# A change to a kernel

A Trainium2 kernel in raw Bass. Each change is traced through the code before it is run; then its result is given, and at the end why.

## The inputs

From the reference program:

~~~python
D_MODEL = 1024
BATCH = 1
SEQ = 256
DEPTH = 2
DEC_BATCH = 8
DEC_SEQ = 1
PAST_LEN = 1024
PAGE_SIZE = 128
BRANCH_W = D_MODEL // 2
HEAD_DIM = 64
ROPE_THETA = 500000.0
EPS = 1e-6
NEG = -1e30
FORCE = 1e9
Q_BLOCK = 128
HG_HEADS = 4
HG_K = BRANCH_W // HG_HEADS
HG_V = BRANCH_W // HG_HEADS
HG_CHUNK = 64
DSA_HEADS = BRANCH_W // HEAD_DIM
DSA_KV_HEADS = 2
IDX_HEADS = 8
IDX_DIM = 64
DSA_TOPK = 256
NSA_HEADS = BRANCH_W // HEAD_DIM
NSA_KV_HEADS = 2
CMP_BLOCK = 32
CMP_STRIDE = 16
CMP_HIDDEN = HEAD_DIM
SEL_BLOCK = 64
SEL_TOPN = 16
WINDOW = 512
DSA_KV_W = DSA_KV_HEADS * HEAD_DIM
NSA_KV_W = NSA_KV_HEADS * HEAD_DIM
IN_SPLITS = (
    HG_HEADS * HG_K, HG_HEADS * HG_K, HG_HEADS * HG_V, BRANCH_W,
    DSA_HEADS * HEAD_DIM, DSA_KV_W, DSA_KV_W, IDX_HEADS * IDX_DIM, IDX_DIM, IDX_HEADS, BRANCH_W,
    NSA_HEADS * HEAD_DIM, NSA_KV_W, NSA_KV_W, NSA_KV_W, NSA_KV_W, NSA_KV_W, NSA_KV_W, NSA_HEADS * 3, BRANCH_W,
    D_MODEL, D_MODEL, D_MODEL,
)
def setup_inputs(seed: int = 0) -> dict:
    key = jax.random.key(seed)
    ks = jax.random.split(key, 20)
    nrm = lambda k, shape, scale: scale * jax.random.normal(k, shape, jnp.float32)
    n_pages = PAST_LEN // PAGE_SIZE
    n_used = DEC_BATCH * n_pages
    n_phys = n_used + (n_used + 3) // 4
    page_table = jax.random.permutation(ks[2], n_phys)[:n_used].reshape(DEC_BATCH, n_pages).astype(jnp.int32)
    wc = min(WINDOW, PAST_LEN)
    return {
        'x_prompt': nrm(ks[0], (BATCH, SEQ, D_MODEL), 1.0),
        'x_sample': nrm(ks[1], (DEC_BATCH, DEC_SEQ, D_MODEL), 1.0),
        'cache_kv': nrm(ks[3], (DEPTH, n_phys, PAGE_SIZE, CACHE_W), 1.0),
        'page_table': page_table,
        'state_win': nrm(ks[4], (DEPTH, DEC_BATCH, wc, WIN_W), 1.0),
        'state_hgrn': nrm(ks[5], (DEPTH, DEC_BATCH, HG_HEADS, HG_K, HG_V), 0.3),
        'norm_g': 1.0 + nrm(ks[6], (DEPTH, D_MODEL), 0.02),
        'w_in': nrm(ks[7], (DEPTH, D_MODEL, IN_COLS), D_MODEL ** -0.5),
        'hgrn_lb_logits': nrm(ks[8], (DEPTH, HG_HEADS * HG_K), 0.5),
        'hgrn_onorm_g': 1.0 + nrm(ks[9], (DEPTH, HG_HEADS * HG_V), 0.02),
        'dsa_qk_norm_g': 1.0 + nrm(ks[10], (DEPTH, 2, HEAD_DIM), 0.02),
        'dsa_idx_k_norm_g': 1.0 + nrm(ks[11], (DEPTH, IDX_DIM), 0.02),
        'nsa_qk_norm_g': 1.0 + nrm(ks[12], (DEPTH, 4, HEAD_DIM), 0.02),
        'nsa_cmp_pe': nrm(ks[13], (DEPTH, 2, CMP_BLOCK, HEAD_DIM), 0.1),
        'nsa_cmp_w1': nrm(ks[14], (DEPTH, 2, CMP_BLOCK * HEAD_DIM, CMP_HIDDEN), (CMP_BLOCK * HEAD_DIM) ** -0.5),
        'nsa_cmp_b1': nrm(ks[15], (DEPTH, 2, CMP_HIDDEN), 0.01),
        'nsa_cmp_w2': nrm(ks[16], (DEPTH, 2, CMP_HIDDEN, HEAD_DIM), CMP_HIDDEN ** -0.5),
        'w_branch': nrm(ks[17], (DEPTH, 3, BRANCH_W, D_MODEL), BRANCH_W ** -0.5),
        'w_out': nrm(ks[18], (DEPTH, D_MODEL, D_MODEL), D_MODEL ** -0.5),
    }
def setup_inputs(seed=0):
    import zlib
    import numpy as np
    out = dict(_drawn_inputs(seed))
    spreads = {}
    factors = {'hgrn_onorm_g': 5.776,
     'dsa_qk_norm_g': 7.088,
     'dsa_idx_k_norm_g': 6.094,
     'nsa_qk_norm_g': 4.405,
     'nsa_cmp_pe': 5.228,
     'nsa_cmp_b1': 43.758}
    for name, (base, spread) in spreads.items():
        noise = np.random.default_rng([zlib.crc32(name.encode()), seed]).standard_normal(out[name].shape)
        drawn = base * np.exp(spread * noise) if base else spread * noise
        out[name] = jnp.asarray(drawn.astype(out[name].dtype))
    for name, factor in factors.items():
        out[name] = (out[name] * factor).astype(out[name].dtype)
    return out
~~~

## The kernel

This version passes the check below. Parts that the changes do not touch are left out, as marked.

~~~python
import numpy as np
import concourse.bass as bass
from concourse import mybir
from contextlib import ExitStack
F32 = mybir.dt.float32
I32 = mybir.dt.int32
ALU = mybir.AluOpType
ACT = mybir.ActivationFunctionType
AXX = mybir.AxisListType.X
D = 1024
LP = 256
NS = 8
LT = LP + NS
# ... lines 14 to 20 left out
KD = D // 128
# ... lines 22 to 32 left out
ROWS = NS * NH
# ... lines 34 to 41 left out
Z_IQ, Z_DQ, Z_NQ, Z_IK, Z_DK, Z_NCK, Z_NSK, Z_NWK, Z_NCV, Z_IW, Z_NBG, Z_HF, Z_HQ = (
# ... lines 43 to 106 left out
LAST_IN_SLOT = {SLOT_AT[_n][0]: _n for _n in STREAM}
CONST = {}
# ... lines 109 to 115 stand in the diff
NCONST = _off
NFIRST = 4 * 128
def constants():
    c = {n: np.zeros((128, w), np.float32) for n, (_, w) in CONST.items()}
    p = np.arange(128)
    c["ident"][:] = np.eye(128)
    c["head_ones"][:] = (p[:, None] // HD == p[None, :] // HD) / HD
    c["ones"][:] = 1
# ... lines 124 to 128 left out
    pos = np.concatenate([np.arange(LP), np.full(NS, PAST)]).astype(np.float32)
    inv = np.float32(500000.0) ** (-np.arange(half, dtype=np.float32) / half)
    ang = (pos[None, :] * inv[:, None]).astype(np.float32).astype(np.float64)
    c["cos"][:] = 1
    for b in (0, HD):
        for r in (0, half):
            c["cos"][b + r:b + r + half] = np.cos(ang)
            c["sin"][b + r:b + r + half] = np.sin(ang)
# ... lines 137 to 142 left out
    q, k = p[:, None], np.arange(LP)[None, :]
    c["causal"][:, :128] = np.where(k[:, :128] <= q, 0, NEG)
    c["causal"][:, 128:] = np.where(k <= q + 128, 0, NEG)
    end = np.arange(NCP) * CS + CB - 1
    for i in range(2):
        ok = end[None, :] <= q + 128 * i
        c["cmp_add"][:, i * NCP:(i + 1) * NCP] = np.where(ok, 0, NEG)
# ... lines 150 to 155 stand in the diff
                               - np.maximum(cs[:, None], ss[None, :]), 0, None) / CB
    c["group_sum"][:] = p[:, None] % ROWS // 4 == np.arange(ROWS)[None, :] // 4
    forced = np.isin(np.arange(NSEL), (0, NSEL - 2, NSEL - 1))
    c["not_forced"][:] = ~forced
    c["forced"][:] = forced * FORCE
    c["order"][:] = np.arange(NSEL) + 1
    return np.concatenate([c[n] for n in CONST], axis=1)
def branch_gate_rows():
    m = np.zeros((24, 3, 4, 128), np.float32)
# ... lines 165 to 168 left out
def hybrid_step(nc, x_prompt, x_sample, cache_kv, page_table, state_win, state_hgrn, norm_g, w_in,
# ... lines 170 to 173 left out
    with ctx:
# ... lines 175 to 181 left out
        hT = sb("hT", [128, KD, LT])
# ... lines 183 to 206 left out
        pt = sb("pt", [1, NS * NPG], I32)
        st = sb("st", [128, 64])
# ... lines 209 to 215 stand in the diff
            assert off + n <= ARENA, (off, shape)
            v = arena[0:rows, off:off + n]
            if len(shape) == 2:
                v = v.rearrange("p (a b) -> p a b", a=shape[0])
            if len(shape) == 3:
                v = v.rearrange("p (a b c) -> p a b c", a=shape[0], b=shape[1])
            if len(shape) == 4:
                v = v.rearrange("p (a b c d) -> p a b c d", a=shape[0], b=shape[1], c=shape[2])
            return v
# ... lines 225 to 236 stand in the diff
        acc = at(12960, 384)
        msk = at(13728, 384)
# ... lines 239 to 249 left out
        S = at(14112, NS, 4, 128)
        E_ = at(18208, 4, LP)
# ... lines 252 to 254 left out
        kT = at(23360, 4, LT)
        fT = at(24416, 4, LT)
# ... lines 257 to 299 left out
        def K(name, rows=128):
            o, w = CONST[name]
            return cst[0:rows, o:o + w]
        ident, head_ones, ones, rot = K("ident"), K("head_ones"), K("ones"), K("rot")
        lvl = K("levels").rearrange("p (l t) -> p l t", l=8).bitcast(I32)
        causal = K("causal")
        ps = ctx.enter_context(nc.psum_tensor("ps", [128, 8, 512], F32))
        all_steps = []
        class Steps:
            def __init__(self, name, steps, lead=0):
                self.sem, self.steps, self.done, self.lead = sem(name), list(steps), 0, lead
                self.n = len(self.steps)
                all_steps.append(self)
            def __call__(self, r, step):
                return r * self.n + (self.steps.index(step) + 1 + self.lead * self.n)
            def before(self, r, step):
                assert self.lead
                return r * self.n + (self.steps.index(step) + 1)
            def mark(self, step):
                assert self.steps[self.done % len(self.steps)] == step, (step, self.steps, self.done)
                self.done += 1
                return 1
# ... lines 322 to 335 left out
        proj_ready, proj_free = sem("proj_ready"), sem("proj_free")
# ... lines 337 to 343 left out
        grp_p = Steps("grp_p", ["rot iq", "ss k", "rot k", "ss dq", "rot dq", "ss nq", "rot nq"])
# ... lines 345 to 353 left out
        skey_p = Steps("skey_p", sum([[f"T {u}"] + [f"dot {u - 1}"] * (u > 0) for u in range(4)], []) + ["dot 3"], lead=1)
        skey_a = Steps("skey_a", [f"T {u}" for u in range(4)])
# ... lines 356 to 363 stand in the diff
        at_a = Steps("at_a", [f"e 0{t}{g}" for t, g in GH] + sum([[f"pt {a}{t}{g}" for t, g in GH] + [f"e {a + 1}{t}{g}" for t, g in GH] * (a < 2)
                                                                 for a in range(3)], []))
# ... lines 366 to 373 left out
        pg_a = Steps("pg_a", sum([[f"K {w}"] + [f"C {w}"] * (w % NU < 4) for w in range(NW)], []))
# ... lines 375 to 386 left out
        ga_v = Steps("ga_v", [f"b {a} {d}" for a in range(3) for d in range(KD)])
        block = ctx.enter_context(nc.Block())
# ... lines 389 to 394 stand in the diff
            return (row[:, t, 128:256], row[:, t, 704:832], wrow[:, t, 128:256])[a]
        def slab_view(name):
# ... lines 397 to 461 left out
        def _(sp):
# ... lines 463 to 466 left out
            def small_loads(l):
# ... lines 468 to 475 left out
                for i, (kv, c) in enumerate(((0, 0), (0, HD), (1, 0))):
                    sp.dma_start(w2[:, i, c:c + HD], nsa_cmp_w2[l, kv]).then_inc(small_in, 16)
            sp.wait_ge(init_done, 2)
            small_loads(0)
            for l in range(DEPTH):
                l1 = bass.ds(l, 1)
                def send(name):
# ... lines 483 to 486 left out
                    if at_ >= NSLOT:
                        old = STREAM[at_ - NSLOT]
                        if old in SLAB_OF:
                            sp.wait_ge(proj_ready, l * NJOB + LAST_JOB[old])
# ... lines 491 to 516 left out
                for h in range(4):
                    sp.dma_start(S[:, :, h, :], state_hgrn[l1, :, h].rearrange("a s k v -> k (a s) v")).then_inc(S_in, 16)
                for name in GATES[3:] + STREAM[len(SLABS):len(SLABS) + 3]:
                    send(name)
                for kv in range(2):
                    for k in range(2):
                        sp.dma_start(w1[:, kv, :, k * HD:k * HD + HD],
                                     nsa_cmp_w1[l, kv].rearrange("(k t q) c -> k q t c", k=2, t=ST)[k]).then_inc(w1_in, 16)
# ... lines 525 to 550 left out
            sp.wait_ge(y_out, 80)
        @block.gpsimd
        def _(pool):
# ... lines 554 to 559 stand in the diff
            for l in range(DEPTH):
                l1 = bass.ds(l, 1)
                one = lambda ap: ap.rearrange("a t c -> (a t) c")
# ... lines 563 to 572 left out
                pool.dma_start(one(s_win[l1, :, WIN - 1, :]), wrow[0:NS, 2, :]).then_inc(rows_out, 16)
                pool.dma_start(s_win[l1, :, 0:WIN - 1, :].rearrange("a s w c -> (a s) w c"),
# ... lines 575 to 581 stand in the diff
                        for g, h in enumerate(halves):
                            nc.gpsimd.tensor_copy(XP[h2, kv, :, g * NPB:(g + 1) * NPB],
                                                  Z[h, z, 0:LP].rearrange("p (n t u) -> p t n u", t=ST, u=2)[:, :, :, u])
                        nc.gpsimd.tensor_copy(XP[h2, kv, :, 2 * NPB:], peT[h2, kv, :].rearrange("p (k t u) -> p t k u", t=ST, u=2)[:, :, :, u])
# ... lines 586 to 604 left out
        def _(pe):
# ... lines 606 to 621 left out
            for k in range(KD):
# ... lines 623 to 625 left out
                nc.tensor.transpose(ps[:, k, LP:LT], xsr[:, c], ident[0:NS, 0:NS]).then_inc(nx_p.sem, nx_p.mark(f"xT {k}"))
# ... lines 627 to 631 left out
            for l in range(DEPTH):
                def project(name, only=None):
# ... lines 634 to 637 left out
                    for j, job in enumerate(jobs):
                        if only not in (None, j):
                            continue
                        n = JOB_AT[name, j]
                        pe.wait_ge(proj_free, l * NJOB + (n + 1))
                        if is_T(job):
                            for k in range(KD):
                                if n == 0:
                                    pe.wait_ge(norm_v.sem, norm_v(l, f"hT {k}"))
                                last = mm(ps[0:job[3], n % 2, 0:LT], v[:, k, job[2]:job[2] + job[3]], hT[:, k, :], start=(k == 0), stop=(k == KD - 1))
                            last.then_inc(proj_ready, 1)
                        else:
                            o, width = job[2], job[3]
                            for t in range(2):
                                for k in range(KD):
                                    last = mm(ps[:, n % 2, t * 256:t * 256 + width], hT[:, k, t * 128:t * 128 + 128],
# ... lines 654 to 659 stand in the diff
                            last.then_inc(proj_ready, 1)
                def group(step):
# ... lines 662 to 665 left out
                    if kind == "ss":
# ... lines 667 to 671 left out
                        last.then_inc(grp_p.sem, grp_p.mark(f"ss {name}"))
# ... lines 673 to 675 left out
                    else:
                        jl = max(JOB_AT[nm, j] for nm in ("iq0", "iq1") for j in range(2))
                        pe.wait_ge(proj_free, l * NJOB + (jl + 3))
# ... lines 679 to 749 left out
                Zq = Z[:, Z_HQ:Z_HQ + 4, :]
                pe.wait_ge(hg_v.sem, hg_v(l, "f"))
# ... lines 752 to 755 left out
                last.then_inc(hg_p.sem, hg_p.mark("a diag"))
                for i in range(8):
                    pe.wait_ge(hg_v.sem, hg_v(l, f"m {i}"))
                    b = 4 if i % 2 == 0 else 2
                    m = M_[:, i % 2, :].rearrange("p (h t) -> p h t", h=4)
                    if i < 7:
                        pe.wait_ge(hg_v.sem, hg_v(l, f"a {i - 2}" if i >= 2 else "a diag"))
# ... lines 763 to 769 left out
                    last.then_inc(hg_p.sem, hg_p.mark(f"a {i}"))
                    project(*next(gates))
                project(*next(gates))
                pe.wait_ge(hg_v.sem, hg_v(l, "a 6"))
                pe.wait_ge(hg_a.sem, hg_a(l, "far"))
                pe.wait_ge(proj_free, l * NJOB + JOB_AT["hi1", 0] + 4)
                for h in range(4):
                    c = slice(h * 128, h * 128 + 128)
                    mm(ps[:, 6, c], HV[:, 0, c], AT[:, 0, h, :], start=True, stop=True)
                    mm(ps[:, 7, c], HV[:, 0, c], AT[:, 2, h, :], start=True, stop=False)
                    last = mm(ps[:, 7, c], HV[:, 1, c], AT[:, 1, h, :], start=False, stop=True)
                last.then_inc(hg_p.sem, hg_p.mark("o"))
                project(*next(gates))
                pe.wait_ge(hg_v.sem, hg_v(l, "m 8"))
                kf = M_[:, 0, :].rearrange("p (h t) -> p h t", h=4)
                for t in range(2):
                    for h in range(4):
# ... lines 787 to 793 stand in the diff
                kft = M_[:, 1, :].rearrange("p (t c) -> p t c", t=2)
                for h in range(4):
                    c = slice(h * 128, h * 128 + 128)
                    mm(ps[:, 4, c], kft[:, 0, c], HV[:, 0, c], start=True, stop=False)
# ... lines 798 to 835 stand in the diff
                        for g, r in enumerate(halves):
                            q = Z[r, zq + j, t * 128:t * 128 + 128]
                            if t == 0:
                                last = mm(ps[:, g, j * 128:j * 128 + 128], q, Z[r, zk, 0:128], start=True, stop=True)
# ... lines 840 to 847 stand in the diff
                        for g in range(2):
                            pe.wait_ge(at_v.sem, at_v(l, f"n {a}{t}{g}"))
                            x = SX[t][:, g, :].rearrange("p (j s) -> p j s", j=4)
                            for kb in range(t + 1):
                                for j in range(4):
                                    last = nc.tensor.transpose(ps[:, (g, 2 + 2 * g + kb)[t], j * 128:j * 128 + 128], x[:, j, kb * 128:kb * 128 + 128], ident)
                            last.then_inc(at_p.sem, at_p.mark(f"t {a}{t}{g}"))
                        pe.wait_ge(at_a.sem, at_a(l, f"pt {a}{t}1"))
                        if a < 2:
# ... lines 857 to 864 stand in the diff
                        last.then_inc(at_p.sem, at_p.mark(f"o {a}{t}"))
                pe.wait_ge(at_v.sem, at_v(l, "ev 21"))
                pe.wait_ge(windows, l + 1)
                pe.wait_ge(w1_in, l * 64 + 64)
                for kv in range(2):
                    for t in range(ST):
                        last = mm(ps[:, kv, 0:2 * NPB + 2], w1[:, kv, t, :], XP[:, kv, t, :], start=(t == 0), stop=(t == ST - 1))
                    last.then_inc(cp_p.sem, cp_p.mark(f"h {kv}"))
# ... lines 873 to 903 left out
                def page_scores(w):
                    s, j = w // NU, w % NU
                    pe.wait_ge(pg_a.sem, pg_a(l, f"K {w}"))
# ... lines 907 to 917 left out
                def compress(g, part):
                    kv = part // 2
# ... lines 920 to 932 left out
                for w in range(NW):
# ... lines 934 to 936 left out
                    if w >= 2:
                        pe.wait_ge(pg_a.sem, pg_a(l, f"K {w - 2}"))
# ... lines 939 to 983 left out
                nc.tensor.transpose(ps[0:NCS, 4, 0:ROWS], sc4[0:ROWS, 0:NCS], ident[0:ROWS, 0:ROWS]).then_inc(dc_p.sem, dc_p.mark("t cmp"))
                pe.wait_ge(dc_a.sem, dc_a(l, "t cmp"))
                mm(ps[halves[1], 3, 0:NSEL], PTc[0:NCS, :], K("cover", NCS), start=True, stop=True).then_inc(dc_p.sem, dc_p.mark("imp"))
# ... lines 987 to 998 left out
                nc.tensor.transpose(ps[0:NS, 4, 384:448], dr[0:ROWS, 32:32 + NS], ident[0:ROWS, 0:ROWS]).then_inc(dc_p.sem, dc_p.mark("PT"))
# ... lines 1000 to 1077 left out
        def _(act):
            A = nc.scalar.activation
            def copy(out, in_, scale=1.0):
                return A(out, in_, ACT.Copy, scale=scale)
# ... lines 1082 to 1084 left out
            act.sem_inc(proj_free, 2)
            for l in range(DEPTH):
                for k in range(KD):
                    act.wait_ge(nx_v.sem, nx_v(l, f"x {k}"))
                    A(SQX[:, k, :], xT[:, k, :], ACT.Square).then_inc(norm_a.sem, norm_a.mark(f"sq {k}"))
# ... lines 1090 to 1092 left out
                A(rstd, rstd, ACT.Exp, scale=-0.5).then_inc(norm_a.sem, norm_a.mark("rstd"))
                if l == 0:
                    act.wait_ge(lb_v, 1)
                    A(lbl[:, 0:DEPTH, :], lbl[:, 0:DEPTH, :], ACT.Exp).then_inc(lb_a, 1)
                def evacuate(name, only=None):
                    for j, job in enumerate(SLAB_OF[name][2]):
# ... lines 1099 to 1101 left out
                        act.wait_ge(proj_ready, l * NJOB + (n + 1))
                        src = ps[0:min(job[3], 128), n % 2, 0:LT]
                        if name[:2] == "hf":
                            A(fT[:, job[1] - Z_HF, :], src, ACT.Sigmoid)
                            A(kT[:, job[1] - Z_HF, :], src, ACT.Sigmoid, scale=-1.0).then_inc(proj_free, 1)
                            continue
                        if job[0] == "Y":
                            copy(Y[:, job[1] // 4, job[1] % 4, :], src).then_inc(proj_free, 1)
                            continue
                        if job[1] in SQUARES and job[0] == "T":
                            b, i, group = SQUARES[job[1]]
                            copy(Z[:, job[1], :], src)
                            A(SQ[b][:, i, :], src, ACT.Square).then_inc(proj_free, 1)
                            if job[1] == (Z_NWK if group == "k" else GROUPS[group][0] + 3):
                                act.drain().then_inc(grp_a.sem, grp_a.mark(f"sq {group}"))
                            continue
                        if job[0] == "T":
                            A(Z[0:job[3], job[1], :], src, ACT.Silu if name[:2] == "hq" else ACT.Copy).then_inc(proj_free, 1)
                            continue
                        dst = {"rows": row, "win": wrow, "hv": HV}[job[1]]
# ... lines 1122 to 1127 stand in the diff
                    act.wait_ge(grp_p.sem, grp_p(l, f"ss {name}"))
                    A(T1[:, 0:n, :], ps[:, 2:2 + n, 0:LT], ACT.Ln, bias=epsb[:, :])
                    act.drain()
                    A(T1[:, 0:n, :], T1[:, 0:n, :], ACT.Exp, scale=-0.5).then_inc(grp_a.sem, grp_a.mark(f"rs {name}"))
                for name in FRONT:
                    if name in SLAB_OF:
                        evacuate(name)
                    elif name[:2] == "ss":
# ... lines 1136 to 1149 left out
                copy(iwP, ps[:, 2, 0:2 * NH].rearrange("p (t h) -> p t h", t=2), IW_SCALE).then_inc(pidx_a.sem, pidx_a.mark("iw"))
# ... lines 1151 to 1154 left out
                for h in range(NH):
# ... lines 1156 to 1158 left out
                    A(RL[:, h % 2, :], ps[:, 4 + h % 2, 0:384], ACT.Relu).then_inc(pidx_a.sem, pidx_a.mark(f"relu {h}"))
# ... lines 1160 to 1171 left out
                act.drain().then_inc(hg_a.sem, hg_a.mark("gates"))
                evacuate("hi0")
                act.wait_ge(skey_p.sem, skey_p(l, "dot 3"))
                A(RI.rearrange("p (b c) -> p b c", b=2), ps[0:ROWS, 6:8, :], ACT.Relu).then_inc(sidx_a.sem, sidx_a.mark("relu"))
                evacuate("hi1")
                act.wait_ge(sidx_p.sem, sidx_p(l, "flat"))
                copy(work[:, 0:PAST].rearrange("p (b c) -> p b c", b=2), ps[0:NS, 2:4, :]).then_inc(sidx_a.sem, sidx_a.mark("flat"))
                gates = iter(GATE_JOBS)
                act.wait_ge(hg_v.sem, hg_v(l, "f"))
                A(D_, fT[:, :, 0:LP], ACT.Ln).then_inc(hg_a.sem, hg_a.mark("ln"))
                DE = (E_, D_)
                for i in range(9):
                    act.wait_ge(hg_v.sem, hg_v(l, f"d {i}"))
                    A(DE[i % 2], DE[i % 2], ACT.Exp).then_inc(hg_a.sem, hg_a.mark(f"e {i}"))
                    if i:
                        evacuate(*next(gates))
                act.wait_ge(hg_p.sem, hg_p(l, "a 7"))
                copy(AT[:, 2, :, :], ps[:, 6, :].rearrange("p (h t) -> p h t", h=4)).then_inc(hg_a.sem, hg_a.mark("far"))
                evacuate(*next(gates))
                act.wait_ge(hg_p.sem, hg_p(l, "o"))
                for t in range(2):
                    last = copy(HO[:, :, t * 128:t * 128 + 128], ps[:, 6 + t, :].rearrange("p (h t) -> p h t", h=4))
                last.then_inc(hg_a.sem, hg_a.mark("o"))
                evacuate(*next(gates))
# ... lines 1196 to 1202 stand in the diff
                evacuate(*next(gates))
# ... lines 1204 to 1217 stand in the diff
                    for t, g in GH:
                        act.wait_ge(at_v.sem, at_v(l, f"s {a}{t}{g}"))
                        x = SX[t][:, g, :].rearrange("p (j s) -> p j s", j=4)
                        c = 8 * t + 4 * g
                        for j in range(4):
                            A(x[:, j, :], x[:, j, :], ACT.Exp, bias=st[:, c + j:c + j + 1], accum_out=sa[:, c + j:c + j + 1])
                        act.drain().then_inc(at_a.sem, at_a.mark(f"e {a}{t}{g}"))
                exps(0)
                for a in range(3):
                    for t, g in GH:
# ... lines 1228 to 1235 left out
                        copy(PT[t][:, g, :].rearrange("p (b c) -> p b c", b=n), ps[:, b:b + n, :]).then_inc(at_a.sem, at_a.mark(f"pt {a}{t}{g}"))
                    if a < 2:
                        exps(a + 1)
                for kv in range(2):
                    act.wait_ge(cp_p.sem, cp_p(l, f"h {kv}"))
                    copy(hB[:, kv, :], ps[HD:128, kv, 0:2 * NPB + 2]).then_inc(cp_a.sem, cp_a.mark(f"hb {kv}"))
                silu_gates(slice(2, 3))
                for kv in range(2):
                    act.wait_ge(cp_v.sem, cp_v(l, f"sum {kv}"))
                    A(hidP[:, kv, :], hS[:, kv, 0:2 * NPB], ACT.Silu, bias=hbias[0:HD, kv:kv + 1]).then_inc(cp_a.sem, cp_a.mark(f"hid {kv}"))
                for kv in range(2):
                    act.wait_ge(cp_p.sem, cp_p(l, f"out {kv}"))
# ... lines 1248 to 1251 left out
                    last.then_inc(cp_a.sem, cp_a.mark(f"out {kv}"))
                act.wait_ge(cp_v.sem, cp_v(l, "s"))
                A(SC, SC, ACT.Exp).then_inc(cp_a.sem, cp_a.mark("e"))
                act.wait_ge(cp_p.sem, cp_p(l, "t"))
                copy(PTC[0:NCP].rearrange("p h t -> p (h t)").rearrange("p (b c) -> p b c", b=4), ps[0:NCP, 0:4, :]).then_inc(cp_a.sem, cp_a.mark("t"))
                A(nbs[0:24, :], Z[32:56, Z_IW, :], ACT.Exp, scale=-1.0).then_inc(cp_a.sem, cp_a.mark("nb"))
                def shift(g):
                    act.wait_ge(dc_p.sem, dc_p(l, f"h {g}"))
                    copy(hbd, ps[HD:128, 7, :].rearrange("p (x n) -> p x n", x=8)[:, :, 1:]).then_inc(dc_a.sem, dc_a.mark(f"hb {g}"))
# ... lines 1261 to 1265 left out
                def take_compressed(g):
                    act.wait_ge(dc_p.sem, dc_p(l, f"w {g}"))
                    copy(ckd[:, 2 * g:2 * g + 2, :].rearrange("p b n -> p (b n)"), ps[:, 7, 0:2 * NCS])
                    copy(CV[0:NCS, 2 * g:2 * g + 2, :].rearrange("p b n -> p (b n)"), ps[0:NCS, 7, 128:384]).then_inc(dc_a.sem, dc_a.mark(f"c {g}"))
                for w in range(NW):
# ... lines 1271 to 1274 left out
                    copy(KT[:, w % 2, :], ps[:, 3 + 2 * (w % 2), :]).then_inc(pg_a.sem, pg_a.mark(f"K {w}"))
# ... lines 1276 to 1298 left out
                copy(PTc[0:NCS, :], ps[0:NCS, 4, 0:ROWS]).then_inc(dc_a.sem, dc_a.mark("t cmp"))
# ... lines 1300 to 1309 left out
                for a in range(3):
                    for d in range(KD):
# ... lines 1312 to 1314 left out
                        A(sig[:, d, :], ps[:, 4 + d % 2, 0:LT], ACT.Sigmoid).then_inc(ga_a.sem, ga_a.mark(f"m {a} {d}"))
            for t in range(2):
                act.wait_ge(y_p.sem, y_p(0, f"y {4 * t + 3}"))
                copy(xr[:, 0, t * 512:t * 512 + 512], ps[:, 4 + t, :]).then_inc(y_a.sem, y_a.mark(f"y {t}"))
        @block.vector
        def _(ve):
            TT, TS, STT, TC = nc.vector.tensor_tensor, nc.vector.tensor_scalar, nc.vector.scalar_tensor_tensor, nc.vector.tensor_copy
# ... lines 1322 to 1340 left out
            def lower_bounds():
# ... lines 1342 to 1345 left out
                TT(lbl[:, 0:DEPTH, :], lbl[:, 0:DEPTH, :], st[:, 0:4].unsqueeze(1).to_broadcast([128, DEPTH, 4]), ALU.subtract).then_inc(lb_v, 1)
# ... lines 1347 to 1354 left out
            for l in range(DEPTH):
                ve.wait_ge(norm_a.sem, norm_a(l, "rstd"))
                for k in range(KD):
                    STT(hT[:, k, :], xT[:, k, :], gx[:, k:k + 1], rstd, ALU.mult, ALU.mult).then_inc(norm_v.sem, norm_v.mark(f"hT {k}"))
                if l == 0:
                    lower_bounds()
                for name in ("iq", "k", "dq", "nq"):
# ... lines 1362 to 1373 left out
                    TT(x, T1[:, 0:n, :], T2[:, 0:n, :], ALU.add).then_inc(grp_v.sem, grp_v.mark(f"zr {name}"))
# ... lines 1375 to 1424 left out
                ve.wait_ge(hg_a.sem, hg_a(l, "gates"))
# ... lines 1426 to 1429 left out
                ve.drain().then_inc(hg_v.sem, hg_v.mark("f"))
                ve.wait_ge(hg_a.sem, hg_a(l, "ln"))
                for h in range(4):
                    nc.vector.tensor_tensor_scan(cb[:, h, :], K("chunk_reset"), D_[:, h, :], 0.0, ALU.mult, ALU.add)
# ... lines 1434 to 1437 left out
                def decays(i):
# ... lines 1439 to 1468 left out
                    ve.drain().then_inc(hg_v.sem, hg_v.mark(f"d {i}"))
                def merge(i, banks, level):
                    ve.wait_ge(hg_p.sem, hg_p(l, "a diag" if i < 0 else f"a {i}"))
# ... lines 1472 to 1475 left out
                    ve.drain().then_inc(hg_v.sem, hg_v.mark("a diag" if i < 0 else f"a {i}"))
                decays(0)
                merge(-1, 2, 7)
                for i in range(9):
                    if i < 8:
                        decays(i + 1)
                    ve.wait_ge(hg_a.sem, hg_a(l, f"e {i}"))
# ... lines 1483 to 1490 left out
                    ve.drain().then_inc(hg_v.sem, hg_v.mark(f"m {i}"))
                    if 1 <= i <= 7:
                        merge(i - 1, 4 if (i - 1) % 2 == 0 else 2, i - 1)
                fq = FQ.rearrange("p h x -> p (h x)")
# ... lines 1495 to 1519 stand in the diff
                    for g in range(2):
                        x = SX[t][:, g, :].rearrange("p (j s) -> p j s", j=4)
                        c = 8 * t + 4 * g
                        if t == 0:
                            STT(x, ps[:, g, :].rearrange("p (j s) -> p j s", j=4), SCALE, m[:, 0:128].unsqueeze(1).to_broadcast([128, 4, 128]), ALU.mult, ALU.add)
                        else:
                            STT(x, ps[:, 2 + 2 * g:4 + 2 * g, :].rearrange("p c (j s) -> p (c j) s", j=2), SCALE, m[:, 128:384].unsqueeze(1).to_broadcast([128, 4, 256]), ALU.mult, ALU.add)
# ... lines 1527 to 1529 left out
                def out_of_psum(a, t):
                    ve.wait_ge(at_p.sem, at_p(l, f"o {a}{t}"))
                    o, c = ps[:, 6 + t, :].rearrange("p (j t) -> p j t", j=4), slice(t * 128, t * 128 + 128)
# ... lines 1533 to 1544 left out
                ve.wait_ge(hg_a.sem, hg_a(l, "rs"))
# ... lines 1546 to 1560 left out
                for kv in range(2):
                    ve.wait_ge(cp_a.sem, cp_a(l, f"hb {kv}"))
                    TT(hS[:, kv, 0:2 * NPB + 1], ps[0:HD, kv, 0:2 * NPB + 1], hB[:, kv, 1:2 * NPB + 2], ALU.add)
                    ve.drain()
                    TT(hbias[0:HD, kv:kv + 1], hS[:, kv, 2 * NPB:2 * NPB + 1], b1[0:HD, kv:kv + 1], ALU.add)\
                        .then_inc(cp_v.sem, cp_v.mark(f"sum {kv}"))
# ... lines 1567 to 1575 left out
                TT(scb, scb, st[:, 0:16].unsqueeze(2).to_broadcast([128, 16, NCP]), ALU.subtract).then_inc(cp_v.sem, cp_v.mark("s"))
# ... lines 1577 to 1616 left out
                def join(g):
                    ve.wait_ge(dc_a.sem, dc_a(l, f"hb {g}"))
                    TT(hsd, ps[0:HD, 7, :].rearrange("p (x n) -> p x n", x=8)[:, :, 0:NCS], hbd, ALU.add).then_inc(dc_v.sem, dc_v.mark(f"sum {g}"))
# ... lines 1620 to 1738 left out
                for d in range(KD):
                    ve.wait_ge(ga_p.sem, ga_p(l, f"o {d}"))
                    TT(xT[:, d, :], xT[:, d, :], ps[:, d % 4, 0:LT], ALU.add).then_inc(nx_v.sem, nx_v.mark(f"x {d}"))
# ... lines 1742 to 1778 left out
~~~

## The check

Each version is built for the chip and then run in the instruction-level simulator with its race detector on. The run must end, and the outputs must be finite and agree with the reference within bounds. A version can fail by a data race, a semaphore race, a deadlock, NaN or inf, wrong values, a read of memory that it has not written, or a refusal by the build. The simulator fills memory that was never written with NaN and refuses most reads of bytes that still belong to an earlier tile. The race detector takes semaphore waits and drains, with what follows from them, as order. Queue order serves between TensorE's matmuls and transposes, except in the row-tile case below; on another engine it does not order a compute instruction's write after an earlier compute instruction's read, whatever the distance. It also counts as data races, when nothing orders them, two engines on one PSUM bank and 32-partition quadrant, reads included; two matmuls from different row tiles of one tiling mode into one bank and quadrant; and two Pool instructions in which different Q7 cores both read or both write the same 16 partitions, the cores being counted from each operand's start partition. A wait on an engine's compute instruction covers its earlier compute instructions. Most reads of SBUF or PSUM bytes last written under another tensor's name are refused, padding included.

## Change 1, to the kernel above

~~~diff
--- before.py
+++ after.py
@@ -109,7 +109,7 @@
 _off = 0
 for _name, _w in (("ident", 128), ("head_ones", 128), ("ones", 128), ("rot", 128), ("cos", LT), ("sin", LT),
                   ("levels", 8 * 128), ("causal", 384), ("cmp_add", 2 * NCP), ("cmp_mul", 2 * NCP),
-                  ("chunk_reset", LP), ("seq_rows", ROWS), ("own_s", NS),
+                  ("chunk_reset", LP), ("seq_rows", ROWS), ("own_s", NS), ("own_32", NS),
                   ("cover", NSEL), ("group_sum", ROWS), ("not_forced", NSEL), ("forced", NSEL), ("order", NSEL)):
     CONST[_name] = (_off, _w)
     _off += _w
@@ -150,6 +150,7 @@
         c["cmp_mul"][:, i * NCP:(i + 1) * NCP] = ok
     c["chunk_reset"][:] = (np.arange(LP) % 64 != 0)
     c["seq_rows"][:NS] = np.arange(NS)[:, None] == np.arange(ROWS)[None, :] // NH
+    c["own_32"][:] = p[:, None] % 32 == np.arange(NS)[None, :]
     c["own_s"][:] = p[:, None] % ROWS // NH == np.arange(NS)[None, :]
     cs, ss = np.arange(NCS) * CS, np.arange(NSEL) * SB
     c["cover"][:NCS] = np.clip(np.minimum(cs[:, None] + CB, ss[None, :] + SB)
@@ -209,7 +210,7 @@
         spare = sb("spare", [128, 1])
         epsb = sb("epsb", [128, 1])
         sa = sb("sa", [128, 64])
-        ARENA = 30480
+        ARENA = 30472
         arena = sb("arena", [128, ARENA])
         def at(off, *shape, rows=128):
             n = int(np.prod(shape))
@@ -225,12 +226,9 @@
         Z = at(0, NZ, LT)
         row = at(7392, 3, CW)
         wrow = at(9888, 3, 2 * 128)
-        HK = at(12192, 512)[0:NS]
-        VD = tuple(at(o, NS, 128)[0:NS] for o in (12704, 18208, 19232, 12704))
+        HVs, HK, od, dqk, FQ = at(11680, 128), at(11808, 128), at(11936, 128), at(12064, NS), at(12192, 4, ROWS)
+        VD = at(18208, NS, 128)
         HSQ = at(26528, 4 * LT)
-        od = at(27584, 512)[0:NS]
-        FQ = at(28096, 4, ROWS)
-        dqk = at(28352, 4, NS)[0:NS]
         HO = at(25472, 4, LT)
         HV = at(10656, 3, BW)
         RL = at(12192, 2, 384)
@@ -356,8 +354,8 @@
         LV = list(range(9))
         hg_a = Steps("hg_a", ["gates", "ln"] + [f"e {i}" for i in LV] + ["far", "o", "kfT", "kd", "sfin", "od", "odT", "sq", "ln ss", "rs"])
         hg_v = Steps("hg_v", ["f", "d 0", "a diag"] + sum([[f"d {i + 1}"] * (i < 8) + [f"m {i}"]
-                     + [f"a {i - 1}"] * (1 <= i <= 7) for i in LV], []) + ["fq", "vd 0", "vd 1", "dqk", "vd 2", "sn 0", "vd 3", "sn 1", "sn 2", "sn 3"])
-        hg_p = Steps("hg_p", ["a diag"] + [f"a {i}" for i in range(8)] + ["o", "kfT", "kd", "sfin", "qk", "od", "kv 0", "odT", "kv 1", "kv 2", "ss", "kv 3"])
+                     + [f"a {i - 1}"] * (1 <= i <= 7) for i in LV], []) + ["fq", "vd", "dqk", "sn 0", "sn 1"])
+        hg_p = Steps("hg_p", ["a diag"] + [f"a {i}" for i in range(8)] + ["o", "kfT", "kd", "sfin", "qk", "od", "kv 0", "odT", "kv 1", "ss"])
         GH = [(t, g) for t in range(2) for g in range(2)]
         at_p = Steps("at_p", ["s 00", "s 01"] + sum([sum([[f"t {a}{t}{g}" for g in range(2)] + [f"s {a + 1}{t}"] * (a < 2) + [f"o {a}{t}"]
                                                          for t in range(2)], []) for a in range(3)], []))
@@ -389,6 +387,8 @@
         cosb = lambda n: K("cos").unsqueeze(1).to_broadcast([128, n, LT])
         sinb = lambda n: K("sin").unsqueeze(1).to_broadcast([128, n, LT])
         halves = (slice(0, HD), slice(HD, 128))
+        eight = [slice(32 * h, 32 * h + NS) for h in range(4)]
+        all4 = slice(0, 96 + NS)
         seq_cols = slice(LP, LT)
         attn = [(0, Z_DQ, Z_DK), (1, Z_NQ, Z_NSK), (2, Z_NQ, Z_NWK)]
         def values(a, t):
@@ -554,6 +554,7 @@
             nc.gpsimd.memset(w2[:, :, :], 0.0)
             nc.gpsimd.memset(QF[:, :, :], 0.0)
             nc.gpsimd.memset(QC[:, :, :], 0.0)
+            nc.gpsimd.memset(HVs, 0.0)
             pool.drain().then_inc(init_done, 1)
             pool.wait_ge(pages_in, 16)
             pages = page_numbers(pool, 1)
@@ -575,7 +576,7 @@
                                state_win[l1, :, 1:WIN, :].rearrange("a s w c -> (a s) w c")).then_inc(win_out, 16)
                 pool.wait_ge(hg_a.sem, hg_a(l, "sfin"))
                 pool.dma_start(p_hgrn[l1, 0].rearrange("a h k v -> k (a h) v"), cb[:, :, 0:128]).then_inc(hg_out, 16)
-                pool.wait_ge(hg_v.sem, hg_v(l, "sn 3"))
+                pool.wait_ge(hg_v.sem, hg_v(l, "sn 1"))
                 pool.dma_start(s_hgrn[l1].rearrange("a s h k v -> k (a s) h v"), S[:, :, :, :]).then_inc(hs_out, 16)
                 for u, h2 in enumerate(halves):
                     for kv, z in enumerate((Z_NCK, Z_NCV)):
@@ -654,6 +655,13 @@
                                               v[:, k, o:o + width], start=(k == 0), stop=(k == KD - 1))
                             last.then_inc(proj_ready, 1)
                             pe.wait_ge(proj_free, l * NJOB + (n + 2))
+                            if job[1] == "hv":
+                                for k in range(KD):
+                                    for i in range(2):
+                                        last = mm(ps[eight[job[4] // 128 + i], (n + 1) % 2, 0:128], hT[:, k, seq_cols],
+                                                  v[:, k, i * 128:i * 128 + 128], start=(k == 0), stop=(k == KD - 1))
+                                last.then_inc(proj_ready, 1)
+                                continue
                             for k in range(KD):
                                 last = mm(ps[0:NS, (n + 1) % 2, 0:width], hT[:, k, seq_cols], v[:, k, o:o + width],
                                           start=(k == 0), stop=(k == KD - 1))
@@ -787,7 +795,7 @@
                         last = nc.tensor.transpose(ps[:, 2 + t, h * 128:h * 128 + 128], kf[:, h, t * 128:t * 128 + 128], ident)
                 last.then_inc(hg_p.sem, hg_p.mark("kfT"))
                 for h in range(4):
-                    last = nc.tensor.transpose(ps[0:NS, 5, h * 128:h * 128 + 128], kT[:, h, seq_cols], ident)
+                    last = mm(ps[eight[h], 5, 0:128], kT[:, h, seq_cols], ident, start=True, stop=True)
                 last.then_inc(hg_p.sem, hg_p.mark("kd"))
                 project(*next(gates))
                 pe.wait_ge(hg_a.sem, hg_a(l, "kfT"))
@@ -798,38 +806,32 @@
                     last = mm(ps[:, 4, c], kft[:, 1, c], HV[:, 1, c], start=False, stop=True)
                 last.then_inc(hg_p.sem, hg_p.mark("sfin"))
                 for h in range(4):
-                    last = mm(ps[0:NS, 2, h * NS:(h + 1) * NS], Zq[:, h, seq_cols], kT[:, h, seq_cols], start=True, stop=True)
+                    last = mm(ps[eight[h], 2, 0:NS], Zq[:, h, seq_cols], kT[:, h, seq_cols], start=True, stop=True)
                 last.then_inc(hg_p.sem, hg_p.mark("qk"))
                 project(*next(gates))
                 pe.wait_ge(S_in, l * 64 + 64)
                 pe.wait_ge(hg_v.sem, hg_v(l, "dqk"))
                 pe.wait_ge(hg_a.sem, hg_a(l, "kd"))
+                for s in range(NS):
+                    for h in range(4):
+                        mm(ps[eight[h], 5, 128:256], FQ[:, h, s * NS:(s + 1) * NS], S[:, s, h, :], start=(s == 0), stop=False)
                 for h in range(4):
-                    c = slice(h * 128, h * 128 + 128)
-                    for s in range(NS):
-                        mm(ps[0:NS, 5, c], FQ[:, h, s * NS:(s + 1) * NS], S[:, s, h, :], start=(s == 0), stop=False)
-                    last = mm(ps[0:NS, 5, c], dqk[:, h, :], HV[0:NS, 2, c], start=False, stop=True)
+                    last = mm(ps[eight[h], 5, 128:256], dqk[eight[h], :], HVs[eight[h], :], start=False, stop=True)
                 last.then_inc(hg_p.sem, hg_p.mark("od"))
-                def outer(h):
-                    pe.wait_ge(hg_v.sem, hg_v(l, f"vd {h}" if h < 2 else f"sn {h - 2}"))
-                    if h > 1:
-                        pe.wait_ge(hg_v.sem, hg_v(l, f"vd {h}"))
-                    for i in range(2):
-                        last = mm(ps[:, (2, 6)[h % 2] + i, :], HK[:, h * 128:h * 128 + 128], VD[h][:, 4 * i:4 * i + 4, :], start=True, stop=True)
-                    last.then_inc(hg_p.sem, hg_p.mark(f"kv {h}"))
+                def outer(i):
+                    for h in range(4):
+                        last = mm(ps[:, (2, 3, 6, 7)[h], :], HK[eight[h], :], VD[eight[h], 4 * i:4 * i + 4, :], start=True, stop=True)
+                    last.then_inc(hg_p.sem, hg_p.mark(f"kv {i}"))
+                pe.wait_ge(hg_v.sem, hg_v(l, "vd"))
                 outer(0)
                 pe.wait_ge(hg_a.sem, hg_a(l, "od"))
-                for h in range(4):
-                    last = nc.tensor.transpose(ps[:, 4, h * NS:(h + 1) * NS], od[:, h * 128:h * 128 + 128], ident[0:NS, 0:NS])
-                last.then_inc(hg_p.sem, hg_p.mark("odT"))
+                nc.tensor.transpose(ps[:, 4, all4], od[all4], ident[all4, all4]).then_inc(hg_p.sem, hg_p.mark("odT"))
+                pe.wait_ge(hg_v.sem, hg_v(l, "sn 0"))
                 outer(1)
-                outer(2)
                 pe.wait_ge(hg_a.sem, hg_a(l, "sq"))
-                pe.wait_ge(hg_v.sem, hg_v(l, "sn 2"))
                 for i in range(3):
-                    last = mm(ps[:, 3 + i, 0:352], ones, HSQ[:, i * 352:(i + 1) * 352], start=True, stop=True)
+                    last = mm(ps[:, (4, 5, 1)[i], 0:352], ones, HSQ[:, i * 352:(i + 1) * 352], start=True, stop=True)
                 last.then_inc(hg_p.sem, hg_p.mark("ss"))
-                outer(3)
                 def scores(a, t):
                     _, zq, zk = attn[a]
                     for j in range(4):
@@ -840,8 +842,9 @@
                             else:
                                 last = mm(ps[:, 2 + 2 * g + j // 2, (j % 2) * 256:(j % 2) * 256 + 256], q, Z[r, zk, 0:256], start=True, stop=True)
                     last.then_inc(at_p.sem, at_p.mark(f"s {a}{t}"))
+                pe.wait_ge(hg_a.sem, hg_a(l, "ln ss"))
                 scores(0, 0)
-                pe.wait_ge(hg_a.sem, hg_a(l, "ln ss"))
+                pe.wait_ge(hg_v.sem, hg_v(l, "sn 1"))
                 scores(0, 1)
                 for a in range(3):
                     for t in range(2):
@@ -857,8 +860,6 @@
                             scores(a + 1, t)
                         if a:
                             pe.wait_ge(at_v.sem, at_v(l, f"ev {a - 1}{t}"))
-                        else:
-                            pe.wait_ge(hg_v.sem, hg_v(l, "sn 3"))
                         for kb in range(t + 1):
                             for g, r in enumerate(halves):
                                 last = mm(ps[r, 6 + t, :], values(a, kb)[:, r], PT[t][:, g, kb * 512:kb * 512 + 512], start=(kb == 0), stop=(kb == t))
@@ -1122,6 +1123,12 @@
                         w, o = job[3], job[4]
                         copy(dst[:, 0:2, o:o + w], ps[:, n % 2, :].rearrange("p (t c) -> p t c", t=2)[:, :, 0:w]).then_inc(proj_free, 1)
                         act.wait_ge(proj_ready, l * NJOB + (n + 2))
+                        if job[1] == "hv":
+                            for i in range(2):
+                                r = eight[o // 128 + i]
+                                last = copy(HVs[r, :], ps[r, (n + 1) % 2, 0:128])
+                            last.then_inc(proj_free, 1)
+                            continue
                         copy(dst[0:NS, 2, o:o + w], ps[0:NS, (n + 1) % 2, 0:w]).then_inc(proj_free, 1)
                 def roots(name):
                     n = GROUPS[name][1]
@@ -1196,7 +1203,7 @@
                 act.wait_ge(hg_p.sem, hg_p(l, "kfT"))
                 copy(M_[:, 1, :].rearrange("p (b c) -> p b c", b=2), ps[:, 2:4, :]).then_inc(hg_a.sem, hg_a.mark("kfT"))
                 act.wait_ge(hg_p.sem, hg_p(l, "kd"))
-                copy(HK, ps[0:NS, 5, :]).then_inc(hg_a.sem, hg_a.mark("kd"))
+                copy(HK[all4], ps[all4, 5, 0:128]).then_inc(hg_a.sem, hg_a.mark("kd"))
                 evacuate(*next(gates))
                 act.wait_ge(hg_p.sem, hg_p(l, "sfin"))
                 copy(cb[:, :, 0:128], ps[:, 4, :].rearrange("p (h v) -> p h v", h=4)).then_inc(hg_a.sem, hg_a.mark("sfin"))
@@ -1204,14 +1211,15 @@
                 act.drain()
                 silu_gates(slice(0, 2))
                 act.wait_ge(hg_p.sem, hg_p(l, "od"))
-                copy(od, ps[0:NS, 5, :]).then_inc(hg_a.sem, hg_a.mark("od"))
+                copy(od[all4], ps[all4, 5, 128:256]).then_inc(hg_a.sem, hg_a.mark("od"))
                 act.wait_ge(hg_p.sem, hg_p(l, "odT"))
-                copy(HO[:, :, seq_cols], ps[:, 4, 0:4 * NS].rearrange("p (h s) -> p h s", h=4)).then_inc(hg_a.sem, hg_a.mark("odT"))
+                copy(HO[:, :, seq_cols], ps[:, 4, 0:128].rearrange("p (h s) -> p h s", h=4)[:, :, 0:NS]).then_inc(hg_a.sem, hg_a.mark("odT"))
                 act.drain()
                 A(HSQ, HO.rearrange("p h t -> p (h t)"), ACT.Square).then_inc(hg_a.sem, hg_a.mark("sq"))
                 act.wait_ge(hg_p.sem, hg_p(l, "ss"))
                 hsq = HSQ.rearrange("p (i c) -> p i c", i=3)
-                A(hsq, ps[:, 3:6, 0:352], ACT.Ln, scale=1.0 / 128, bias=epsb[:, :]).then_inc(hg_a.sem, hg_a.mark("ln ss"))
+                A(hsq[:, 0:2, :], ps[:, 4:6, 0:352], ACT.Ln, scale=1.0 / 128, bias=epsb[:, :])
+                A(hsq[:, 2, :], ps[:, 1, 0:352], ACT.Ln, scale=1.0 / 128, bias=epsb[:, :]).then_inc(hg_a.sem, hg_a.mark("ln ss"))
                 act.drain()
                 A(HSQ, HSQ, ACT.Exp, scale=-0.5).then_inc(hg_a.sem, hg_a.mark("rs"))
                 def exps(a):
@@ -1495,25 +1503,19 @@
                 ve.memset(fq, 0.0)
                 ve.drain()
                 TT(FQ[:, :, 0:ROWS:NS + 1], Z[:, Z_HQ:Z_HQ + 4, seq_cols], fT[:, :, seq_cols], ALU.mult).then_inc(hg_v.sem, hg_v.mark("fq"))
-                def diagonal_values(h):
-                    TT(VD[h], HV[0:NS, 2:3, h * 128:h * 128 + 128].to_broadcast([NS, NS, 128]),
-                       ident[0:NS, 0:NS].unsqueeze(2).to_broadcast([NS, NS, 128]), ALU.mult).then_inc(hg_v.sem, hg_v.mark(f"vd {h}"))
-                diagonal_values(0)
-                diagonal_values(1)
+                TT(VD[all4], HVs[all4].unsqueeze(1).to_broadcast([96 + NS, NS, 128]),
+                   K("own_32")[all4].unsqueeze(2).to_broadcast([96 + NS, NS, 128]), ALU.mult).then_inc(hg_v.sem, hg_v.mark("vd"))
                 ve.wait_ge(hg_p.sem, hg_p(l, "qk"))
-                TT(dqk, ps[0:NS, 2, 0:4 * NS].rearrange("p (h s) -> p h s", h=4), ident[0:NS, 0:NS].unsqueeze(1).to_broadcast([NS, 4, NS]), ALU.mult)\
-                    .then_inc(hg_v.sem, hg_v.mark("dqk"))
-                diagonal_values(2)
+                TT(dqk[all4], ps[all4, 2, 0:NS], K("own_32")[all4], ALU.mult).then_inc(hg_v.sem, hg_v.mark("dqk"))
                 ve.wait_ge(S_in, l * 64 + 64)
-                for h in range(4):
-                    ve.wait_ge(hg_p.sem, hg_p(l, f"kv {h}"))
-                    b = (2, 6)[h % 2]
-                    for s in range(NS):
-                        STT(S[:, s, h, :], S[:, s, h, :], fT[:, h, LP + s:LP + s + 1], ps[:, b + s // 4, (s % 4) * 128:(s % 4) * 128 + 128],
-                            ALU.mult, ALU.add)
-                    ve.drain().then_inc(hg_v.sem, hg_v.mark(f"sn {h}"))
-                    if h == 0:
-                        diagonal_values(3)
+                for i in range(2):
+                    ve.wait_ge(hg_p.sem, hg_p(l, f"kv {i}"))
+                    for h in range(4):
+                        for s in range(4):
+                            x = S[:, 4 * i + s, h, :]
+                            c = LP + 4 * i + s
+                            STT(x, x, fT[:, h, c:c + 1], ps[:, (2, 3, 6, 7)[h], s * 128:s * 128 + 128], ALU.mult, ALU.add)
+                    ve.drain().then_inc(hg_v.sem, hg_v.mark(f"sn {i}"))
                 def masked(a, t):
                     ve.wait_ge(at_p.sem, at_p(l, f"s {a}{t}"))
                     m = msk if a == 0 else causal
~~~

### Trace

1. Hunks in order.
 - Constants: `own_32`, 8 columns. `ARENA` drops 30480 → 30472.
 - Arena views: HVs, HK, od, dqk move to 11680..12072, FQ to 12192, one VD to 18208.
 - `hg_v` ends "vd", "dqk", "sn 0", "sn 1"; `hg_p` ends "kv 0", "odT", "kv 1", "ss".
 - `eight` and `all4` are slices at partitions 0/32/64/96 and 0:104.
 - Pool: memset of HVs; its "sn 3" wait becomes "sn 1".
 - PE: the sample rows of hv jobs go to quadrants. kd, qk, od, outer, odT are recast. ss goes to banks 4, 5, 1. The scores waits move.
 - ACT: HVs copies, HK/od/HO copies, Ln in two parts.
 - DVE: one vd, one dqk, two S updates.

2. Space and names. `NCONST` grows by 8 floats and the arena shrinks by 8, so the total is equal. The highest changed view is VD at 18208+1024 = 19232; HSQ still ends at 27584. Whether an unprinted view ends above 30472 is in lines left out. `constants()` concatenates by `CONST` order, and `p % 32 == arange(8)` is [128,8]. The new column range lies past `NFIRST`, in the part that also holds `chunk_reset`, which DVE reads before "vd".

3. Do the views overlap? HV is 10656 + 1536 = 12192, so its third row is 11680..12192. That row's writer, `copy(dst[0:NS, 2, ...])`, is skipped for hv by `continue`, and its printed readers are replaced. HVs ends 11808, HK 11936, od 12064, dqk 12072: disjoint, and clear of HV rows 0 and 1. FQ covers 12192..12448, inside RL. RL was written by "relu h" long before; FQ's memset follows "m 8" and its drain. VD is exactly E_ (18208..19232). E_ is last written by ACT at "e 8" and read on DVE for "m 8"; `ve.drain().then_inc(... "m {i}")` precedes the vd write.

4. hv projection. For hi0, `job[4]//128` = 0, giving quadrants 0 and 1; for hi1, 256//128 = 2, giving quadrants 2 and 3. Each k issues i=0 and i=1, K=128, M=8, N=128, bank (n+1)%2. Do the two open groups clear each other? The Trainium skill's PSUM page says `first_mm` clears the bank over only the quadrants written, so the groups are independent. The slice `v[:, k, i*128:...]` drops `o`; this agrees only if job[2] is 0. `hi1` counts as one two-slot job (`JOB_AT["hi1", 0] + 4`: 2 initial frees plus n+2), a 256-wide slab in its own view. The table itself is left out. One proj_ready per half and one proj_free per half still match: ACT waits n+2, copies both quadrants, and increments on the second.

5. Padding rows of HVs. `VD[all4]` reads HVs partitions 8..31 and so on, which ACT's HVs copies never write. `nc.gpsimd.memset(HVs, 0.0)` wrote them before `init_done`; SP waits `init_done` ≥ 2 before slab loads, PE follows the loads, ACT follows PE, DVE follows ACT at "e 8". Ordered. Could an early tenant of 11680 race with the memset? Placements of the starting buffers are left out. If a later tenant overwrites the padding with finite data, own_32 zeroes it, and those VD rows are not read by `outer` anyway.

6. kd and HK. `mm(ps[eight[h], 5, 0:128], kT[:, h, seq_cols], ident)` yields [8,128] per quadrant. Bank 5's earlier contents were merged: PE waited "a 6". ACT copies `ps[all4, 5, 0:128]`: were rows 8..31 ever written? Yes: `ps[:, 4 + h % 2, 0:384]` is read as whole rows by Relu for the index scores, and the level products filled it later. Stale values go into HK rows that `HK[eight[h], :]` skips.

7. qk and dqk. Bank 2 was evacuated by "kfT", on which PE waited before sfin. DVE reads `ps[all4, 2, 0:NS]`, padding being the finite transposes of kfT, times own_32 = 0. The row at 32h+s keeps its diagonal. PE waits "dqk" before touching bank 2 again.

8. od. For s=0..7 and h=0..3, start at s=0 clears only quadrant h of bank 5; HK's copy is finished by the "kd" wait. The last add uses row tile h and quadrant h, K=8. Two row tiles in one quadrant? For h=3: operands at partition 96, output at 96; only that row tile reaches that quadrant in the 32-by-32 mode, while the preceding group is K=128. dqk diagonal times HVs head h gives qk·v, matching the old term. Closed.

9. outer. `HK[eight[h]]` with `VD[eight[h], 4*i:4*i+4]`: K=8, N=512, one bank, h → 2, 3, 6, 7. Each bank gets a single row tile, in both trips. Banks 6 and 7 were released by ACT "o", covered by the "kd" wait; 2 and 3 by "kfT" and "dqk". Trip 1 waits "sn 0", after DVE's reads. S is read by PE od before "kv 0", which DVE awaits before writing S. DVE column LP+4i+s, PSUM column s*128: first i=0 s=0 → LP, middle i=1 s=0 → LP+4, last → LP+7. Correct.

10. odT. `od[all4]` is [104,128], identity 104×104, output `ps[:, 4, 0:104]`. Bank 4 was read for "sfin", earlier on ACT than "od". ACT reads columns 32h..32h+7, the last 96..103, all written. The padding rows of od carry the stale bank 5 columns of "a 6"; could an inf there poison the transpose? The decay formulas are left out; nothing printed makes them non-finite.

11. ss. Banks 4 and 5 are free after "sq" (odT and od copies). Bank 1: PE has run 8+1+1+1+1 = 12 gate jobs, and ACT evacuated 8+1+1+1+1 = 12 before its "od" copy, so bank 1 is free. Ln reads 4:6 and then 1, and the increment is on the second. `scores(0, 0)` writes banks 0 and 1 after "ln ss". `scores(0, 1)` writes 2..5 after "sn 1". The removed "sn 3" wait guarded banks 6 and 7; "sn 1" precedes those writes in PE order.

12. Deadlock? PE chain: vd and dqk need only qk; "kv 0" → "sn 0" → "kv 1" → "sn 1"; ACT od → odT → sq needs PE odT, issued before the "sn 0" wait. No cycle. Mark orders: DVE fq, vd, dqk, sn 0, sn 1; PE qk, od, kv 0, odT, kv 1, ss; both agree with the lists. Pool on "sn 1" reads S after the drain; PE's reads of HK and VD are done by then. "sn 1" may now precede "ss", but HSQ outlived "sn 3" before as well, so XP could not rely on it.

13. Weighing. Operands start at legal partitions, banks are handed over by waits, and the arithmetic matches. Remaining doubt is in unprinted placements (the early memset, the arena top) and in the stale padding. The riskiest new access is the ss write into bank 1 followed by scores; it is closed by `pe.wait_ge(hg_a.sem, hg_a(l, "ln ss"))` ahead of `scores(0, 0)`. The forecast is a pass.

Verdict before the run: it passes the check (chance of passing: 82 in 100).

### Result

The version passed the check. It also gave the right result on a Trainium2 chip.

## Why change 1 passed

A near version failed with a data race:

~~~text
PsumBankConflict: PSUM bank conflict (core 0): PE WRITE(ps) and the earlier PE WRITE(ps) both use PSUM bank 4, partitions 0-31, and nothing orders them: the earlier instruction is PE instruction #740 and engine PE is only synchronized with PE instructions through #735. PSUM collision: two Tensor Engine matmuls from different row tiles (stationary operands at SBUF partitions 0 and 32, tiling mode 32x128) write the same PSUM bank quadrant (partitions 0-127 and 0-127) without ordering. The PE array runs different row tiles of one tiling mode concurrently; on trn2 this is NRT error 1004 (PSUM_COLLISION) at 4 or more fp32 columns per matmul and silently wrong sums at 1-2 columns.
[cut]
~~~

From that version to this one:

~~~diff
--- before.py
+++ after.py
@@ -826,7 +826,5 @@
                 outer(0)
                 pe.wait_ge(hg_a.sem, hg_a(l, "od"))
-                for h in range(4):
-                    last = nc.tensor.transpose(ps[:, 4, h * NS:(h + 1) * NS], od[eight[h], :], ident[eight[h], eight[h]])
-                last.then_inc(hg_p.sem, hg_p.mark("odT"))
+                nc.tensor.transpose(ps[:, 4, all4], od[all4], ident[all4, all4]).then_inc(hg_p.sem, hg_p.mark("odT"))
                 pe.wait_ge(hg_v.sem, hg_v(l, "sn 0"))
                 outer(1)
@@ -1216,5 +1214,5 @@
                 copy(od[all4], ps[all4, 5, 128:256]).then_inc(hg_a.sem, hg_a.mark("od"))
                 act.wait_ge(hg_p.sem, hg_p(l, "odT"))
-                copy(HO[:, :, seq_cols], ps[:, 4, 0:4 * NS].rearrange("p (h s) -> p h s", h=4)).then_inc(hg_a.sem, hg_a.mark("odT"))
+                copy(HO[:, :, seq_cols], ps[:, 4, 0:128].rearrange("p (h s) -> p h s", h=4)[:, :, 0:NS]).then_inc(hg_a.sem, hg_a.mark("odT"))
                 act.drain()
                 A(HSQ, HO.rearrange("p h t -> p (h t)"), ACT.Square).then_inc(hg_a.sem, hg_a.mark("sq"))
~~~

The easiest break is "odT". The rows of `od` for the four heads now begin at partitions 0, 32, 64 and 96. The near version moved them with four transposes of `od[eight[h], :]`, all into bank 4, each over partitions 0-127. Its message names bank 4, stationary operands at partitions 0 and 32, and mode 32x128. It does not name the heads; likely the pair is h=0 and h=1.

The rule, given by the message, the PSUM page and the check, is that different row tiles of one tiling mode may not write one bank and quadrant without ordering. Disjoint 8-column ranges do not help.

This version issues one transpose, `nc.tensor.transpose(ps[:, 4, all4], od[all4], ident[all4, all4])`, which spans 104 partitions in one instruction, so no second row tile writes bank 4. The result has a 32-column stride, and ACT takes `[:, :, 0:NS]` of each group.

The change's other small-row-tile matmuls stay apart in two ways. The `dqk` matmuls write quadrant h of bank 5 from row tile h. `outer` gives head h a bank of its own from `(2, 3, 6, 7)`. The passing kernel before the change had its `od` rows at partitions 0-7 only, so its four transposes shared one row tile.

The trace in hindsight. Steps 8 and 9 asked the deciding row-tile question for the `dqk` matmuls and `outer`. Step 10 checked bank 4's release, the column stride and the padding for "odT", but did not ask it there, where the near version failed. Step 13 named the bank 1 `ss` write as riskiest instead. The pass with finite outputs settles, for the tested inputs, the stale padding doubts of steps 5, 6 and 10, and the correctness of step 4's slice without `o`. Steps 2, 4, 5 and 10 rested partly on left-out lines: view placements, the job table and the decay formulas.

To carry over. When a change moves matmul or transpose operands to partitions 0, 32, 64 and 96, list for each such loop the row tile, bank and output quadrants. Different row tiles of one tiling mode need different banks or quadrants, or a wait or an explicit drain between them, and a transpose's output may cover all four quadrants.
